# A change to a kernel

A Trainium2 kernel in Tile. Each change is traced through the code before it is run; then its result is given, and at the end why.

## The inputs

From the reference program:

~~~python
D_MODEL = 1024
BATCH = 1
SEQ = 2048
DEPTH = 1
PLE_DIM = 256
MIX_WIDTH = D_MODEL
GDN_WIDTH = MIX_WIDTH // 2
HGRN_WIDTH = MIX_WIDTH - GDN_WIDTH
HEAD_DIM = 128
GDN_HEADS = GDN_WIDTH // HEAD_DIM
HGRN_HEADS = HGRN_WIDTH // HEAD_DIM
CONV_WIDTH = 4
GDN_CHUNK = 64
HGRN_CHUNK = 16
D_FF = 4 * D_MODEL
EPS = 1e-6
OFF_GDN_QKV = 0
OFF_GDN_Z = OFF_GDN_QKV + 3 * GDN_WIDTH
OFF_GDN_A = OFF_GDN_Z + GDN_WIDTH
OFF_GDN_B = OFF_GDN_A + GDN_HEADS
OFF_HG_F = OFF_GDN_B + GDN_HEADS
OFF_HG_I = OFF_HG_F + HGRN_WIDTH
OFF_HG_Q = OFF_HG_I + HGRN_WIDTH
OFF_HG_G = OFF_HG_Q + HGRN_WIDTH
IN_COLS = OFF_HG_G + HGRN_WIDTH
kernel_name = 'hymba_gdn_hgrn2_sandwich_ple'
_drawn_inputs = setup_inputs
def setup_inputs(seed: int = 0) -> dict:
    key = jax.random.key(seed)
    ks = jax.random.split(key, 20)
    f32 = jnp.float32
    nrm = lambda k, shape, scale: scale * jax.random.normal(k, shape, f32)
    gain = lambda k, shape: 1.0 + 0.02 * jax.random.normal(k, shape, f32)
    return {
        'x': jax.random.normal(ks[0], (BATCH, SEQ, D_MODEL), f32),
        'p': jax.random.normal(ks[1], (DEPTH, BATCH, SEQ, PLE_DIM), f32),
        'pre_mix_norm': gain(ks[2], (DEPTH, D_MODEL)),
        'w_in': nrm(ks[3], (DEPTH, D_MODEL, IN_COLS), D_MODEL ** -0.5),
        'gdn_conv': nrm(ks[4], (DEPTH, CONV_WIDTH, 3 * GDN_WIDTH), CONV_WIDTH ** -0.5),
        'gdn_a_log': jnp.log(jax.random.uniform(ks[5], (DEPTH, GDN_HEADS), f32, 1.0, 16.0)),
        'gdn_dt_bias': nrm(ks[6], (DEPTH, GDN_HEADS), 0.1),
        'gdn_norm': gain(ks[7], (DEPTH, HEAD_DIM)),
        'hgrn_lb_logits': nrm(ks[8], (DEPTH, HGRN_WIDTH), 1.0),
        'hgrn_norm': gain(ks[9], (DEPTH, HEAD_DIM)),
        'w_out': nrm(ks[10], (DEPTH, MIX_WIDTH, D_MODEL), MIX_WIDTH ** -0.5),
        'post_mix_norm': gain(ks[11], (DEPTH, D_MODEL)),
        'pre_mlp_norm': gain(ks[12], (DEPTH, D_MODEL)),
        'w_mlp_up': nrm(ks[13], (DEPTH, D_MODEL, D_FF), D_MODEL ** -0.5),
        'w_mlp_down': nrm(ks[14], (DEPTH, D_FF, D_MODEL), D_FF ** -0.5),
        'post_mlp_norm': gain(ks[15], (DEPTH, D_MODEL)),
        'w_ple_proj': nrm(ks[16], (DEPTH, PLE_DIM, D_MODEL), PLE_DIM ** -0.5),
        'ple_norm': gain(ks[17], (DEPTH, D_MODEL)),
        'w_ple_gate': nrm(ks[18], (DEPTH, D_MODEL, D_MODEL), D_MODEL ** -0.5),
    }
def setup_inputs(seed=0):
    import zlib
    import numpy as np
    out = dict(_drawn_inputs(seed))
    spreads = {}
    factors = {'gdn_a_log': 4.188,
     'gdn_dt_bias': 8.0,
     'gdn_norm': 21.2,
     'hgrn_norm': 15.867,
     'post_mix_norm': 10.544,
     'pre_mlp_norm': 14.339,
     'post_mlp_norm': 18.501,
     'ple_norm': 36.394}
    for name, (base, spread) in spreads.items():
        noise = np.random.default_rng([zlib.crc32(name.encode()), seed]).standard_normal(out[name].shape)
        drawn = base * np.exp(spread * noise) if base else spread * noise
        out[name] = __import__('jax').numpy.asarray(drawn.astype(out[name].dtype))
    for name, factor in factors.items():
        out[name] = (out[name] * factor).astype(out[name].dtype)
    return out
~~~

## The kernel

This version passes the check below. Parts that the changes do not touch are left out, as marked.

~~~python
from contextlib import ExitStack
from functools import partial
import numpy as np
import concourse.bass as bass
import concourse.tile as tile
from concourse import mybir
from concourse._compat import with_exitstack
F32 = mybir.dt.float32
F32R = mybir.dt.float32r
BF16 = mybir.dt.bfloat16
U32 = mybir.dt.uint32
AF = mybir.ActivationFunctionType
ALU = mybir.AluOpType
AX = mybir.AxisListType
PSUM = bass.MemoryType.PSUM
DRAM = bass.MemoryType.DRAM
P = 128
T = 2048
D = 1024
KD = D // P
QT = 512
NQ = T // QT
NC = QT // P
FF = 4096
PLE = 256
EPS = 1e-6
LEVELS = (1, 2, 4, 8, 16, 32, 64)
SB = 32
NB = P // SB
GR = P // (NC * NB)
GC = SB // GR
R_PREMIX, R_POSTMIX, R_PREMLP, R_POSTMLP, R_PLE = 0, 8, 16, 24, 32
R_GNORM, R_HNORM, R_LB, R_CONV = 40, 41, 42, 46
N_ROWS = R_CONV + 48
C_IDENT, C_NEG, C_UNIT, C_MASK = 0, 1, 3, 4
N_CONST = C_MASK + len(LEVELS)
OUT_ORDER = ("00 01 02 03 04 05 06 07 17 16 15 12 13 14 10 11 20 21 30 22 31 23 32 24 33 34 25 26 27 35 36 37")
SHARE = 6
TOGETHER = ((1, 7), (1, 6))
OUT_STEPS = (1, 5) + tuple(range(7, 20)) + (29, 31)
OUT_LAST = (1, 5) + tuple(range(6, 19)) + (20, 24)
MLP_STEPS = (1, 7) + tuple(range(9, 27, 2))
AMID_STEPS = (1, 7) + tuple(range(12, 39, 3))
A_STEPS = ((3, 6, 7, 8, 9, 10, 12, 14) + tuple(range(16, 24)) + (24, 26, 28, 30, 32, 34, 36)
           + tuple(o for c in range(38, 54, 4) for o in (c, c + 1.5, c + 2.5))
           + (53, 55, 57, 59, 60, 61, 63, 64))
I_STEPS = (22,)
B_STEPS = (24, 26, 28, 30, 32, 34, 36, 38, 40, 42, 44, 45, 46, 48, 50, 52, 53, 54, 56, 57)
A_AHEAD = (-8, -6)
A_FIRST = (3, 7, 8, 8, 9, 10, 12, 14) + tuple(range(16, 24)) + (24, 26, 29, 32, 34, 36, 37)
A_LAST = (A_STEPS[:16] + (24, 25, 27, 28, 29, 30, 31) + tuple(range(32, 44))
          + (44, 47, 49, 50, 51, 52, 54, 55))
B_LAST = tuple(range(24, 34)) + (35, 36, 37, 39, 41, 42, 43, 44, 46, 47)
LAST = 44
EMBED_STEPS = (tuple(range(2, 14, 2)) + tuple(range(20, 32, 2)) + tuple(range(36, 48, 2)) + tuple(range(52, 60, 2))
# ... lines 56 to 72 left out
def trunk(ctx, tc, x, xT, pT, vecs, w_in, w_ab, gdn_a_log, gdn_dt_bias, w_out, w_up, w_down,
          w_ple, w_gate, consts, out):
    nc = tc.nc
    V, S, G, PE = nc.vector, nc.scalar, nc.gpsimd, nc.tensor
    cp = ctx.enter_context(tc.tile_pool(name="cp", bufs=1))
    ra = ctx.enter_context(tc.tile_pool(name="ra", bufs=10))
    wctx = ctx.enter_context(ExitStack())
    wp = wctx.enter_context(tc.tile_pool(name="wp", bufs=3, side="right"))
    st = ctx.enter_context(tc.tile_pool(name="st", bufs=2))
    sm = ctx.enter_context(tc.tile_pool(name="sm", bufs=3))
    dr = ctx.enter_context(tc.tile_pool(name="dr", bufs=1, space=DRAM))
    pm = ctx.enter_context(tc.tile_pool(name="pm", bufs=2, space=PSUM))
    pp = ctx.enter_context(tc.tile_pool(name="pp", bufs=4, space=PSUM))
    ph = pp
    po = ctx.enter_context(tc.tile_pool(name="po", bufs=2, space=PSUM))
    def bank(name, pool=None):
        return (pool or pm).tile([P, QT], F32, tag="ps", name=name)
    def blk(c):
        return slice(c * P, (c + 1) * P)
    mixers = ctx.enter_context(ExitStack())
    cm = mixers.enter_context(tc.tile_pool(name="cm", bufs=1))
    cst = cm.tile([P, N_CONST, P], F32, name="cst")
    rows = cp.tile([N_ROWS, P], F32, name="rows")
    dec = cp.tile([4, 2], F32, name="dec")
    ident = cst[:, C_IDENT, :]
    negm = cst[:, C_NEG : C_NEG + 2, :]
    unit = cst[:, C_UNIT, :].rearrange("p (g i) -> p g i", i=SB)
    mask = [cst[:, C_MASK + n, : P if n else P // 2] for n in range(len(LEVELS))]
    cols = cp.tile([P, N_ROWS], F32, name="cols")
    ple_w = cp.tile([P, KD], F32, name="ple_w")
    def col(r):
        return cols[:, r : r + 1]
    lg = cols[:, R_LB : R_LB + 4]
    bounds = cp.tile([P, 5, 4], F32, name="bounds")
    lb, lb1, ha, hna, hb = (bounds[:, i] for i in range(5))
    nexpa = cp.tile([4, 1], F32, name="nexpa")
    def vectors():
        ps = bank("ps_rows", pp)
# ... lines 111 to 123 left out
    mhalf = cp.tile([P, NC], F32, name="mhalf")
    V.memset(mhalf, -0.5)
    one = cm.tile([P, P], F32, name="one")
    ones = cp.tile([P, P], F32R, name="ones")
    V.memset(one, 1.0)
    V.tensor_copy(ones, one)
    def rsqrt(v):
        G.tensor_tensor(v, v, mhalf, ALU.pow)
    def split(t, eng, raw):
        S.activation(t[:, 0], raw, AF.Copy)
        eng.tensor_tensor(t[:, 1], raw, t[:, 0], ALU.subtract)
    def weights(name, src, k=KD):
        w = wp.tile([P, 2, k, P], F32R, tag="whl", name=f"w_{name}")
        raw = wp.tile([P, k, P], F32, tag="raw", name=f"raw_{name}", bufs=2)
        nc.sync.dma_start(raw, src)
        split(w, G, raw)
        return w
    cached, sumd = {}, {}
    def keep(key, w):
        c = dr.tile([P, 2 * KD * P], F32, name=f"cache_{key}")
        nc.sync.dma_start(c, w.bitcast(F32).rearrange("p h k n -> p (h k n)"))
        cached[key] = c
    def reload(key, name):
        w = wp.tile([P, 2, KD, P], F32R, tag="whl", name=f"w_{name}")
        nc.sync.dma_start(w.bitcast(F32).rearrange("p h k n -> p (h k n)"), cached[key])
        return w
    def gemm(ps, terms):
        n = len(terms)
        for i, (a, b) in enumerate(terms):
            PE.matmul(ps, a, b, start=i == 0, stop=i == n - 1)
    def project(ps, w, xt):
        terms = []
        for k, xk in enumerate(xt):
            terms += [(w[:, 0, k, :], xk[:, 0, :]), (w[:, 0, k, :], xk[:, 1, :]), (w[:, 1, k, :], xk[:, 0, :])]
        gemm(ps, terms)
    def operand(pool, src, name, scale=None, rsb=None, raw=None, stage=None):
        if raw is None:
            raw = stage.tile([P, QT], F32, tag="ld", name=f"raw_{name}", bufs=2)
            nc.sync.dma_start(raw, src)
        if scale is not None:
            V.scalar_tensor_tensor(raw, raw, scale, rsb, ALU.mult, ALU.mult)
        t = pool.tile([P, 2, QT], F32R, tag="ring", name=name)
        split(t, V, raw)
        return t
    def plain(t):
        return t[:, 1].bitcast(F32)
    def split_in_place(t):
        S.activation(t[:, 0], plain(t), AF.Copy)
        V.tensor_tensor(t[:, 1], plain(t), t[:, 0], ALU.subtract)
    pair, turns = [False], [0]
    def squares(acc, src, k, name, eng=V):
        if acc is None:
            acc = st.tile([P, QT], F32, tag="acc", name=f"acc_{name}", bufs=3)
            S.activation(acc, src, AF.Square)
        else:
            turns[0] += 1
            if pair[0] and turns[0] % 2:
                sq = st.tile([P, QT], F32, tag="late", name=f"sq_{name}_{k}")
            else:
                sq = st.tile([P, QT], F32, tag="sq", name=f"sq_{name}_{k}", bufs=1)
# ... lines 184 to 186 left out
    def spread(m, name):
        rd = dr.tile([1, QT], F32, name=f"rd_{name}")
        nc.sync.dma_start(rd.rearrange("o (p n) -> (o p) n", n=NC), m)
        return rd
    def spread_load(rd, name, pool=None, tag="rsb", bufs=2):
        rsb = (pool or st).tile([P, QT], F32, tag=tag, name=f"rsb_{name}", bufs=bufs)
        nc.sync.dma_start(rsb, rd.broadcast_to([P, QT]))
        return rsb
    def row_norm(acc, scale, eps, name):
        out = []
        for _ in norm_steps(acc, scale, eps, name, out.append):
            pass
        return out[0]
    def tok(q):
        return slice(q * QT, (q + 1) * QT)
    mixd = [[dr.tile([P, QT], F32, name=f"mixd{q}_{k}") for k in range(KD)] for q in range(NQ)]
    h1d = [[dr.tile([P, QT], F32, name=f"h1d{q}_{k}") for k in range(KD)] for q in range(NQ)]
    h2d = [[dr.tile([P, QT], F32, name=f"h2d{q}_{k}") for k in range(KD)] for q in range(NQ)]
    ed = [[dr.tile([P, QT], F32, name=f"ed{q}_{k}") for k in range(KD)] for q in range(NQ)]
    yod = {q: [dr.tile([P, QT], F32, name=f"yod{q}_{d}") for d in range(KD)] for q in (0, 2, 3)}
    ple_r = [None] * NQ
    def norm_steps(acc, scale, eps, name, done, pool=None):
        hl = st.tile([P, 2, QT], F32R, tag="hl", name=f"hl_{name}", bufs=1)
        split(hl, V, acc)
        yield
        ps = bank(f"nrm_{name}", pool or pp)
# ... lines 213 to 216 left out
        sd = dr.tile([1, QT], F32, name=f"sd_{name}")
        nc.sync.dma_start(sd, row)
        yield
        m = sm.tile([P, NC], F32, tag="m", name=f"m_{name}")
# ... lines 221 to 225 left out
        rd = dr.tile([1, QT], F32, name=f"rd_{name}")
        nc.sync.dma_start(rd.rearrange("o (p n) -> (o p) n", n=NC), m)
        done(rd)
    def stage_ple(i, name):
        raw = wp.tile([P, KD, P], F32, tag="raw", name=f"raw_{name}", bufs=2)
        nc.sync.dma_start(raw.rearrange("p (d k) n -> p d k n", k=2),
                          w_ple[4 * i : 4 * i + 4].rearrange("d p k n -> p d k n"))
        def ready(eng):
            w = wp.tile([P, 2, KD, P], F32R, tag="whl", name=f"w_{name}")
            for half in range(2):
                sl = slice(half * KD // 2, (half + 1) * KD // 2)
                split(w[:, :, sl], eng, raw[:, sl])
            return w
        return ready
    def embed_tile(q, d, w, pt, accs, pool, bufs):
        ps = bank(f"mme_{q}_{d}")
        project(ps, w[:, :, 2 * (d % 4) : 2 * (d % 4) + 2], pt)
        e = pool.tile([P, QT], F32, tag="ld", name=f"e{q}_{d}", bufs=bufs)
        S.activation(e, ps, AF.Copy)
        accs[q] = squares(accs[q], ps, d, f"e{q}")
        return lambda: nc.sync.dma_start(ed[q][d], e)
    ctx.enter_context(tc.manual_schedule(engines={mybir.EngineType.PE}))
    x_r, xts, accs = {}, {0: []}, {0: None, 1: None}
    turn, second = [0], []
    def next_pool():
        turn[0] += 1
        return ra if (turn[0] - 1) % 28 < 10 else second[0]
    xin = {}
    def mix_operands(q):
        xin[q] = []
        for k in range(KD):
            t = next_pool().tile([P, 2, QT], F32R, tag="ring", name=f"mixT{q}_{k}")
            nc.sync.dma_start(plain(t), mixd[q][k])
            split_in_place(t)
            xin[q].append(t)
            yield
# ... lines 262 to 272 left out
    def ready_at(n):
        return 0 if n < 3 else sorted(last_use[:n])[n - 3] + 1
    def stage_at(n):
        return 0 if n < 4 else ready_at(n - 2) + 1
    def stage_out(n):
        staged_out[n] = wp.tile([P, KD, P], F32, tag="raw", name=f"raw_out{n}", bufs=2)
        nc.sync.dma_start(staged_out[n], w_out[tile_of[n]])
    def ready_out(n):
        ready[n] = wp.tile([P, 2, KD, P], F32R, tag="whl", name=f"w_out{n}")
        split(ready[n], V, staged_out.pop(n))
    def ready_halves(n):
        ready[n] = wp.tile([P, 2, KD, P], F32R, tag="whl", name=f"w_out{n}")
        raw = staged_out.pop(n)
        for sl in (slice(0, KD // 2), slice(KD // 2, KD)):
            split(ready[n][:, :, sl], V, raw[:, sl])
            yield
    clock, agenda = [0], {}
    def tick():
        for gen in agenda.pop(clock[0], ()):
            next(gen, None)
        clock[0] += 1
    def half():
        for gen in agenda.pop(clock[0] - 0.5, ()):
            next(gen, None)
    with ExitStack() as ectx:
        es = ectx.enter_context(tc.tile_pool(name="es", bufs=1))
        with tc.manual_schedule(engines={mybir.EngineType.SP, mybir.EngineType.Activation, mybir.EngineType.DVE}):
            ple0 = stage_ple(0, "plea0")
            praw = [es.tile([P, 2, QT], F32, name=f"praw{q}") for q in range(2)]
            nc.sync.dma_start(praw[0], pT[:, tok(0)].rearrange("(k p) t -> p k t", p=P))
            rows4 = x[tok(0), :].rearrange("(p c) d -> p c d", c=NC)
            xs = es.tile([P, NC, D], F32, name="xs")
# ... lines 305 to 312 left out
            xraw = es.tile([P, KD, QT], F32, name="xraw")
            def load_xraw(ks):
                for k in ks:
                    nc.sync.dma_start(xraw[:, k : k + 2],
                                      xT[k * P : (k + 2) * P, tok(0)].rearrange("(k p) t -> p k t", p=P))
# ... lines 318 to 320 left out
            ss = sm.tile([P, NC], F32, tag="ss", name="ss_x0")
# ... lines 322 to 341 left out
            def scale_x(k):
                if k < KD:
                    V.scalar_tensor_tensor(xraw[:, k], xraw[:, k], col(R_PREMIX + k), rsb, ALU.mult, ALU.mult)
            def put_x():
                k = len(xts[0])
                xts[0].append(operand(ra, None, f"xt0_{k}", raw=xraw[:, k]))
# ... lines 348 to 359 left out
    with mixers as mctx:
        mp = mctx.enter_context(tc.tile_pool(name="mp", bufs=1))
        m2 = mctx.enter_context(tc.tile_pool(name="m2", bufs=2))
        def flat(t):
            return t.rearrange("p a b -> p (a b)")
        def mt(name, tag, bufs=1, shape=(P, NC, P)):
            return mp.tile(list(shape), F32, tag=tag, name=name, bufs=bufs)
        hist = mp.tile([P, 12, 3], F32, name="hist")
        bound = mp.tile([P, 12, 3], F32, name="bound")
        V.memset(bound, 0.0)
        um = {lev: mp.tile([P, NC // 2, P], F32, name=f"um{lev}") for lev in (5, 6)}
        part = {lev: mp.tile([P, NC // 2, P], F32, name=f"part{lev}") for lev in (5, 6)}
        xt_full = mp.tile([P, NC, P], F32, name="xt_full")
# ... lines 373 to 375 left out
        for h in range(8):
            s0 = mp.tile([P, P], F32, tag=f"S{h}", name=f"S{h}_0", bufs=2)
            G.memset(s0, 0.0)
            state[h] = s0
        def x_scale(q):
            ss2 = sm.tile([P, 2, NC], F32, tag="ss2", name=f"ss2_x{q}")
            rows4 = x[tok(q), :].rearrange("(p c) d -> p c d", c=NC)
            halves, loaded = [(c, a) for c in range(NC) for a in range(2)], []
            for i in range(len(halves) + 1):
                if i < len(halves):
                    c, a = halves[i]
                    t = m2.tile([P, QT], F32, tag="ld", name=f"xs{q}_{c}_{a}", bufs=2)
# ... lines 388 to 394 left out
            ss = sm.tile([P, NC], F32, tag="ss", name=f"ss_x{q}")
# ... lines 396 to 400 left out
        def stage(name, src, k=KD):
            raw = wp.tile([P, k, P], F32, tag="raw", name=f"raw_{name}", bufs=2)
            nc.sync.dma_start(raw, src)
            def ready():
                w = wp.tile([P, 2, k, P], F32R, tag="whl", name=f"w_{name}")
                split(w, V, raw)
                return w
            return ready
        gb = mt("gb", "gb", 1, (36, QT))
        V.memset(gb, 0.0)
        def decays(ps, q):
            sp = m2.tile([4, QT], F32, tag="tmp", name=f"sp_{q}")
            se = m2.tile([4, QT], F32, tag="th", name=f"se_{q}")
# ... lines 414 to 423 left out
            gd = dr.tile([4, QT], F32, name=f"gd{q}")
# ... lines 425 to 435 left out
            gcol = sm.tile([P, NC, 36], F32, tag="gcol", name=f"gcol_{q}", bufs=2)
# ... lines 437 to 439 left out
        def boundary():
            w = cols[:, R_CONV : R_CONV + 36].rearrange("p (t j) -> p t j", t=3)
            V.tensor_tensor(bound, hist, w[:, 0, :, None].broadcast_to([P, 12, 3]), ALU.mult)
            for tap, n in ((1, 2), (2, 1)):
                t = sm.tile([P, 12, n], F32, tag="bt", name=f"bt{tap}", bufs=1)
                V.tensor_tensor(t, hist[:, :, tap:], w[:, tap, :, None].broadcast_to([P, 12, n]), ALU.mult)
                V.tensor_tensor(bound[:, :, :n], bound[:, :, :n], t, ALU.add)
        def conv_silu(ps, j, name, tag, bufs, back):
            acc = m2.tile([P, QT], F32, tag="tmp", name=f"acc_{name}")
# ... lines 449 to 454 left out
            y = m2.tile([P, QT], F32, tag=tag, name=f"y_{name}", bufs=bufs)
            def last():
                if back:
                    S.activation(even(y), even(acc), AF.Silu)
                    S.activation(odd(y), odd_back(acc), AF.Silu)
                else:
                    S.activation(y, acc, AF.Silu)
            call(clock[0] + 1, last)
            return y
        def by_pair(t):
            return t.rearrange("p (n two) i -> p n two i", two=2)
        def odd_back(t):
            return t.rearrange("p (n two b i) -> p n two b i", two=2, b=NB, i=SB)[:, :, 1, ::-1]
        def odd(t):
            return t.rearrange("p (n two b i) -> p n two b i", two=2, b=NB, i=SB)[:, :, 1]
        def even(t):
            return t.rearrange("p (n two i) -> p n two i", two=2, i=P)[:, :, 0]
        def turned(src, name, pool=None):
            ps = bank(f"t_{name}", pool)
            for c in range(NC):
                PE.transpose(ps[:, blk(c)], src[:, blk(c)], ident)
            return ps
        def gate(ps, name):
            zt = m2.tile([P, QT], F32, tag="zt", name=f"zt_{name}", bufs=4)
            S.activation(zt, ps, AF.Silu)
            return zt
        def finish(q, h, pso, zt, extra, eps, n):
            og = st.tile([P, QT], F32, tag="late", name=f"og_{n}")
            sq = st.tile([P, QT], F32, tag="acc", name=f"osq_{n}", bufs=3)
# ... lines 484 to 494 left out
            nc.sync.dma_start(mixd[q][h], og)
        halves = [slice(0, P // 2), slice(P // 2, P)]
        def rows_of(g):
            return slice(g * SB, (g + 1) * SB)
        def gdn_mixer(q, h, live):
            n = f"g{q}_{h}"
            gf = mt(f"gf_{n}", "gf")
            nc.sync.dma_start(flat(gf), decay[q][0][h : h + 1, :].broadcast_to([P, QT]))
            yield
            gcol = decay[q][1]
            gc = gcol[:, :, h : h + 1].rearrange("p c o -> p (c o)")
            beta = gcol[:, :, 32 + h : 33 + h].rearrange("p c o -> p (c o)")
            cd = sm.tile([P, NC], F32, tag="cd", name=f"cd_{n}")
            both = sm.tile([P, 2, NC], F32, tag="tail", name=f"tail_{n}")
# ... lines 509 to 514 left out
            ncc = sm.tile([P, NC], F32, tag="cc", name=f"cc_{n}")
# ... lines 516 to 522 left out
            ssk = sm.tile([P, NC], F32, tag="ssk", name=f"ssk_{n}")
            rk = sm.tile([P, NC], F32, tag="rk", name=f"rk_{n}")
            inv = sm.tile([P, NC], F32, tag="inv", name=f"inv_{n}")
            psk = turned(kT, f"k{n}", pp)
            ktail = mt(f"kt_{n}", "ktail", 2)
            for c in range(NC):
                junk = m2.tile([P, P], BF16, tag="jk", name=f"jk_{n}_{c}")
# ... lines 530 to 543 left out
            q2 = m2.tile([P, QT], F32, tag="q2", name=f"q2_{n}")
# ... lines 545 to 562 left out
            ud = dr.tile([NC, NB, SB, SB], F32, name=f"ud_{n}")
# ... lines 564 to 605 left out
            xd = dr.tile([NC, NB, SB, SB], F32, name=f"xd_{n}")
            nc.sync.dma_start(xd.rearrange("c b (g j) i -> (c b g) (j i)", g=GR), flat(xs))
            yield
            xt = mt(f"xt_{n}", "xt", 1, (P, NC, P // 2))
            xn = mt(f"xn_{n}", "xn", 1, (P, NC, P // 2))
            G.memset(xn, 0.0)
            for g in range(NB):
                nc.sync.dma_start(xn[rows_of(g), :, rows_of(g % 2)], xd[:, g].rearrange("c j i -> j c i"))
            yield
            V.transpose(flat(xt), flat(xn))
            yield
            def pairs(out, lhsT, rhs):
                for p in range(2):
                    PE.matmul(out[:, p], lhsT[:, p], rhs[:, p], start=True, stop=True)
            def two(t):
                return t.rearrange("p (n two) i -> p n (two i)", two=2)
            def pair_bank(name):
                return bank(f"{name}_{n}", pp)[:, : QT // 2].rearrange("p (a i) -> p a i", a=2)
            def ends(t):
                return bass.AP(t.tensor, t.offset, [list(t.ap[0]), [P, 2], [3 * SB, 2], [1, SB]])
            def half_bank(name):
                return bank(f"{name}_{n}", pp)[:, : QT // 4].rearrange("p (a i) -> p a i", a=2)
            psp = half_bank("psp5")
            pairs(psp, um[5], ends(xn))
            for g in range(NB):
                S.activation(part[5][rows_of(g), :, rows_of(g ^ 1)], psp[rows_of(g), :, rows_of(0 if g % 2 else 1)],
                             AF.Copy)
            yield
            psx, pst = half_bank("psx5"), half_bank("pst5")
            pairs(psx, two(xt), ends(part[5]))
            pairs(pst, part[5], two(xt)[:, :, SB : 3 * SB])
            for g, to in ((1, 0), (2, 1)):
                V.tensor_copy(by_pair(xn)[rows_of(g), :, g // 2, rows_of(to)], psx[rows_of(g), :, rows_of(to)])
            for g in range(NB):
                S.activation(two(xt)[rows_of(g), :, rows_of(1 + g % 2)], pst[rows_of(g), :, rows_of(g % 2)], AF.Copy)
            yield
            psp = pair_bank("psp6")
            pairs(psp, um[6], two(xn))
            for a in range(2):
                S.activation(part[6][halves[1 - a], :, halves[a]], psp[halves[1 - a], :, halves[a]], AF.Copy)
            yield
            psd = pair_bank("psd6")
            pairs(psd, part[6], two(xt))
            xf = by_pair(xt_full)
            for a in range(2):
                S.activation(xt_full[halves[a], :, halves[a]], xt[halves[a]], AF.Copy)
            for a in range(2):
                S.activation(xf[halves[a], :, a, halves[1 - a]], psd[halves[a], :, halves[a]], AF.Copy)
            yield
            pso = bank(f"pso_{n}", po)
            for c in range(NC):
                s = state[h]
                psa = bank(f"psa_{n}_{c}", pp)[:, :P]
                PE.matmul(psa, kT[:, blk(c)], s, start=True, stop=True)
                r = m2.tile([P, P], F32, tag="r", name=f"r_{n}_{c}", bufs=1)
# ... lines 661 to 664 left out
                w = m2.tile([P, P], F32, tag="w", name=f"w_{n}_{c}")
# ... lines 666 to 669 left out
                s2 = mp.tile([P, P], F32, tag=f"S{h}", name=f"S_{n}_{c}", bufs=2)
# ... lines 671 to 676 left out
        def side(t, n, s, late):
            h = n // 2
            return bass.AP(t.tensor, t.offset + (s if late else 0),
                           [list(t.ap[0]), [h - s if late else h + s, 2], [2 * s, h // (2 * s)], [1, s]])
        def side_of_chunks(t, s, late):
            return bass.AP(t.tensor, t.offset + (s if late else 0),
                           [list(t.ap[0]), [QT // 2 - s if late else QT // 2 + s, 2], [P, 2], [2 * s, P // (2 * s)], [1, s]])
        def fold(dst, src, func, scale=1.0):
            for odd in range(2):
                t = src.rearrange("p (n two t) -> p n two t", two=2, t=P)[:, :, odd]
                S.activation(dst[:, odd * QT // 2 : (odd + 1) * QT // 2].rearrange("p (n t) -> p n t", t=P),
                             t[:, :, ::-1] if odd else t, func, scale=scale)
        def hgrn_mixer(q, h, live):
            n = f"h{q}_{h}"
            f, qk, v, zt = (live.pop(x) for x in ("f", "qk", "v", "z"))
            qq, k = qk[:, 0], qk[:, 1]
            att = mt(f"att_{n}", "att")
            columns_of = flat(att)
            both = mt(f"hb_{n}", "hkt", 1, (P, 2, QT // 2))
            g = mt(f"gg_{n}_0", "gg0", 1, (P, QT // 2))
            fv = f.rearrange("p (n two) -> p n two", two=2)
            own = columns_of[:, : QT // 2]
            def by_half(t, s):
                return t.rearrange("p (a n s) -> p a n s", a=2, s=s)
            S.activation(by_half(both[:, 0], 1), side(qq, QT, 1, True), AF.Copy)
            V.tensor_tensor(by_half(own, 1), side(qq, QT, 1, False), side(k, QT, 1, False), ALU.mult)
            V.tensor_tensor(side(k, QT, 1, False), side(k, QT, 1, False), side(f, QT, 1, True), ALU.mult)
            V.tensor_tensor(g, fv[:, :, 0], fv[:, :, 1], ALU.mult)
            V.tensor_tensor(side(qq, QT, 1, False), side(qq, QT, 1, False), side(f, QT, 1, False), ALU.mult)
            V.tensor_tensor(side(qq, QT, 1, True), side(qq, QT, 1, True), by_half(g, 1), ALU.mult)
            yield
            S.activation(by_half(both[:, 1], 2), side(qq, QT, 2, True), AF.Copy)
            yield
            for lev, s in enumerate(LEVELS):
                if lev == 0:
                    continue
                nb = QT // s
                m = nb // 4
                if lev == 1:
                    ps0 = bank(f"at_{n}_d", ph)[:, : QT // 2]
                    PE.matmul(ps0, one, own, start=True, stop=True)
                    ps1 = bank(f"at_{n}_{lev}", ph).rearrange("p (c n) -> p c n", c=NC)
                    for c in range(NC):
                        PE.matmul(ps1[:, c, :], k[:, blk(c)], both[:, :, c * P // 2 : (c + 1) * P // 2],
                                  start=True, stop=True)
                    chunks = ps1.rearrange("p (a b) n -> p a b n", a=2)
                    eye = bass.AP(ident.tensor, ident.offset, [list(ident.ap[0]), [1, 2], [0, 2], [2, P // 2], [1, 1]])
                    V.tensor_tensor(side_of_chunks(columns_of, 1, False),
                                    ps0.rearrange("p (a b n s) -> p a b n s", a=2, b=2, s=1), eye, ALU.mult)
                    V.tensor_tensor(side_of_chunks(columns_of, 1, True), chunks[:, :, :, : P // 2, None],
                                    mask[0][:, None, None, :, None].broadcast_to([P, 2, 2, P // 2, 1]), ALU.mult)
                    ps = chunks[:, :, :, P // 2 :]
                else:
                    ps = bank(f"at_{n}_{lev}", ph)[:, : QT // 2].rearrange("p (a b n) -> p a b n", a=2, b=2)
                    for c in range(2):
                        queries = bass.AP(qq.tensor, qq.offset + c * P + s,
                                          [list(qq.ap[0]), [QT // 2 - s, 2], [2 * s, P // (2 * s)], [1, s]])
                        PE.matmul(ps[:, :, c, :], keys[:, blk(c)], queries, start=True, stop=True)
                late, early = (side(g, nb, 1, x).broadcast_to([P, 2, m, s]) for x in (True, False))
                V.tensor_tensor(side(k, QT, s, False), side(k, QT, s, False), late, ALU.mult)
                if 2 * s < P:
                    keys = m2.tile([P, QT // 2], F32, tag="keys", name=f"keys_{n}_{lev}")
                    S.activation(keys.rearrange("p (n a s) -> p a n s", a=2, s=2 * s), side(k, QT, 2 * s, False), AF.Copy)
                V.tensor_tensor(side(qq, QT, s, True), side(qq, QT, s, True), early, ALU.mult)
                V.copy_predicated(side_of_chunks(columns_of, s, True),
                                  mask[lev].rearrange("p (a n s) -> p a n s", a=2, s=s).bitcast(U32)[:, :, None]
# ... lines 743 to 753 left out
            s3 = mp.tile([P, NC - 1, P], F32, tag="Sx", name=f"Sx_{n}")
            s = [state[4 + h]] + [s3[:, c] for c in range(NC - 1)]
            s.append(mp.tile([P, P], F32, tag=f"S{4 + h}", name=f"S_{n}", bufs=2))
# ... lines 757 to 773 left out
        def to_k(ps, q, h, g, b):
            g["k"] = conv_silu(ps, 4 + h, f"kg{q}_{h}", "kT", 2, True)
        def to_q(ps, q, h, g, b):
            g["q"] = conv_silu(ps, h, f"qg{q}_{h}", "qT", 2, False)
        def to_v(ps, q, h, g, b):
            g["v"] = conv_silu(ps, 8 + h, f"vg{q}_{h}", "vT", 1, True)
        def to_z(ps, q, h, g, b):
            g["z"] = gate(ps, f"zg{q}_{h}")
        def to_f(ps, q, h, g, b):
            n = f"h{q}_{h}"
            th = m2.tile([P, QT], F32, tag="th", name=f"th_{n}")
            fold(th, ps, AF.Tanh, 0.5)
            f = m2.tile([P, QT], F32, tag="f", name=f"f_{n}", bufs=1)
            qk = m2.tile([P, 2, QT], F32, tag="qk", name=f"qk_{n}")
            S.activation(f, th, AF.Identity, scale=ha[:, h : h + 1], bias=hb[:, h : h + 1])
            S.activation(qk[:, 1], th, AF.Identity, scale=hna[:, h : h + 1], bias=ha[:, h : h + 1])
            b["f"], b["qk"] = f, qk
        def to_i(ps, q, h, g, b):
            iT = m2.tile([P, QT], F32, tag="tmp", name=f"iT_h{q}_{h}")
            fold(iT, ps, AF.Copy)
            b["i"] = iT
        def turn_i(q, h, b):
            n = f"h{q}_{h}"
            v = m2.tile([P, NC, P], F32, tag="v", name=f"v_{n}", bufs=2)
            S.activation(flat(v), turned(b.pop("i"), f"i{n}", ph), AF.Copy)
            b["v"] = v
            yield
        def to_hq(ps, q, h, g, b):
            fold(b["qk"][:, 0], ps, AF.Silu)
        def to_hg(ps, q, h, g, b):
            b["z"] = gate(ps, f"gh{q}_{h}")
        KINDS = ((4, to_k), (0, to_q), (12, to_z), (8, to_v), (16, to_f), (20, to_i), (24, to_hq), (28, to_hg))
        decay = {}
        works = []
        def at(t, gen, offsets):
            for o in offsets:
                agenda.setdefault(t + o, []).append(gen)
        def call(t, fn):
            def once():
                fn()
                yield
            at(t, once(), (0,))
        STEPS = SPT = 3
# ... lines 817 to 838 left out
        def early_outs():
            for j, (q, d) in enumerate(order):
# ... lines 841 to 854 left out
                y = m2.tile([P, QT], F32, tag="ld", name=f"yo{q}_{d}", bufs=2)
# ... lines 856 to 861 left out
        def stage_work(j):
            if j < len(works) and works[j][3] == 0:
                staged[j] = stage(works[j][0], works[j][2])
        def split_work(j):
            if j < len(works):
                split_w[j] = staged.pop(j)() if j in staged else reload(works[j][1], works[j][0])
        def keep_work(j):
            if works[j][3] == 0:
                keep(works[j][1], split_w[j])
        def load_x(q):
            rsb = spread_load(x_r[q], f"x{q}", m2, "rsx", 1)
            raws = {}
            def load(k):
                raws[k] = m2.tile([P, QT], F32, tag="ld", name=f"raw_xt{q}_{k}", bufs=2)
                nc.sync.dma_start(raws[k], xT[blk(k), tok(q)])
            def scale(k):
                V.scalar_tensor_tensor(raws[k], raws[k], col(R_PREMIX + k), rsb, ALU.mult, ALU.mult)
            def ready(k):
                t = ra.tile([P, 2, QT], F32R, tag="ring", name=f"xt{q}_{k}")
                split(t, V, raws.pop(k))
                xts[q].append(t)
# ... lines 883 to 886 left out
            for k in (2, 4):
                t = wp.tile([P, 2, QT], F32, tag="raw", name=f"raw_xt{q}_{k}", bufs=2)
# ... lines 889 to 903 left out
        def down_sums(g):
            a = [wp.tile([P, 2, QT], F32, tag="raw", name=f"wd{g}_{i}", bufs=2) for i in range(2)]
# ... lines 906 to 915 left out
            for i, names in enumerate((("2", "3"), ("4", "1"))):
                c = dr.tile([P, 2 * QT], F32, name=f"sumd{g}_{i}")
# ... lines 918 to 965 left out
    ctx.enter_context(tc.tile_pool(name="pad", bufs=1)).tile([P, 48], F32, name="pad")
    second.append(ctx.enter_context(tc.tile_pool(name="rb", bufs=18, reuse_waits="tile")))
    f2 = ctx.enter_context(tc.tile_pool(name="f2", bufs=1, reuse_waits="tile"))
    octx = ctx.enter_context(ExitStack())
    tp = octx.enter_context(tc.tile_pool(name="tp", bufs=2, reuse_waits="tile"))
    beat = [0]
    def later(gen, offsets):
        for o in offsets:
            agenda.setdefault(clock[0] + o, []).append(gen)
    def mm(ps, a, b, start, stop):
        if beat[0] % 8 == 0:
            tick()
        beat[0] += 1
        PE.matmul(ps, a, b, start=start, stop=stop)
    def product(ps, w, xt, start=True, stop=True):
        terms = []
        for wk, xk in zip(w, xt):
            terms += [(wk[0], xk[:, 0, :]), (wk[0], xk[:, 1, :]), (wk[1], xk[:, 0, :])]
        n = len(terms)
        for i, (a, b) in enumerate(terms):
            mm(ps, a, b, start and i == 0, stop and i == n - 1)
    def columns(*tiles):
        return [(t[:, 0, k, :], t[:, 1, k, :]) for t in tiles for k in range(t.shape[2])]
    def ytile(name):
        return f2.tile([P, QT], F32, tag="y", name=name, bufs=16)
    def late(src, name):
        t = st.tile([P, QT], F32, tag="late", name=name)
        nc.sync.dma_start(t, src)
        return t
    h1_r = [None] * NQ
    def rstd_steps(acc, scale, eps, name, done, pool=None, home=None, wait=False):
        hl = st.tile([P, 2, QT], F32R, tag="hl", name=f"hl_{name}", bufs=1)
        split(hl, V, acc)
        yield
        ps = bank(f"nrm_{name}", pool or pp)
        PE.matmul(ps, ones, hl[:, 0, :], start=True, stop=False)
        PE.matmul(ps, ones, hl[:, 1, :], start=False, stop=True)
        r = home() if home else st.tile([P, QT], F32, tag="rsb", name=f"r_{name}", bufs=2)
        t = st.tile([P, QT], F32, tag="sq", name=f"rr_{name}", bufs=1)
# ... lines 1005 to 1014 left out
    def row_of(rows, q):
        def store(r):
            rows[q] = dr.tile([1, QT], F32, name=f"row{len(kept_rows)}")
            kept_rows.append(rows[q])
            nc.sync.dma_start(rows[q], r[0:1, :])
        return store
# ... lines 1021 to 1040 left out
    def residual_by_dma(q, ys, rsb, skip, gain, dst, name, sums):
        total, lag = None, 5
        for d in range(KD + lag):
            yield
            if d < KD:
                V.scalar_tensor_tensor(ys[d], ys[d], col(gain + d), rsb, ALU.mult, ALU.mult)
                G.dma_start(ys[d], skip(d), accum_op=ALU.add)
            if d >= lag:
                total = squares(total, ys[d - lag], d - lag, f"{sums}{q}")
                nc.sync.dma_start(dst[d - lag], ys[d - lag])
        yield
        return total
    def normed(q, ys, acc, skip, gain, dst, name, sums=None, pool=None):
        rd = []
        yield from rstd_steps(acc, 1.0 / D, EPS, f"{name}{q}", rd.append, pool)
        if name == "o":
            total = yield from residual_by_dma(q, ys, rd[0], skip, gain, dst, name, sums)
        else:
            total = yield from residual(q, lambda d: ys[d], rd[0], skip, gain, dst, name, sums)
        if sums is not None:
            yield from rstd_steps(total, 1.0 / D, EPS, f"{sums}{q}", partial(h1_r.__setitem__, q), pool,
                                  lambda: tp.tile([P, QT], F32, tag="rsn", name=f"rn{q}"))
    o_r = {}
    def passed(q):
        rsb = spread_load(o_r[q], f"po{q}")
        def y_of(d):
            y = ytile(f"yp{q}_{d}")
            nc.sync.dma_start(y, yod[q][d])
            return y
        total = yield from residual(q, y_of, rsb, lambda d: xT[blk(d), tok(q)], R_POSTMIX, h1d[q], "p", "h")
        yield from rstd_steps(total, 1.0 / D, EPS, f"h{q}", row_of(h1_r, q), po, wait=True)
    def run(gen):
        for _ in gen:
            pass
    tops = {}
    def moving(half, n, k, raw):
        x = next_pool().tile([P, 2, QT], F32R, tag="ring", name=f"t{n}_{half}_{k}")
        split(x, V, raw)
        tops[half][n].append(x)
    def start_operands(half):
        tops[half] = {n: [] for n in ("11", "3", "1", "2", "21", "4", "22")}
    first_b = {}
    def early_operands():
        start_operands(0)
        for k in range(KD // 2):
            for n, kk in (("11", k), ("21", k + KD // 2)):
                b = first_b[kk] = ytile(f"be_{kk}")
                nc.sync.dma_start(b, h1d[0][kk])
                V.scalar_tensor_tensor(b, b, col(R_PREMLP + kk), h1_r[0], ALU.mult, ALU.mult)
                moving(0, n, k, b)
                yield
# ... lines 1092 to 1142 left out
    def once(make):
        kept = []
        def get():
            if not kept:
                kept.append(make())
            return kept[0]
        return get
    prep, x = None, {}
    def u_block(n, t, raw):
        x[n] = t
        split(t.rearrange("p h k n -> p h (k n)"), V, raw)
    def two_blocks(*them):
        w = wp.tile([P, 2, KD, P], F32R, tag="whl", name=f"w_u{them[0][0]}")
        halves = [w[:, :, : KD // 2], w[:, :, KD // 2 :]]
        for t, it in zip(halves, them):
            if it:
                u_block(it[0], t, it[1])
        return halves[1]
# ... lines 1161 to 1166 left out
    def load_back():
        for j in finished:
            yield
            q, d = order[j]
            made[q][d] = ytile(f"yo{q}_{d}")
            nc.sync.dma_start(made[q][d], yod[q][d])
# ... lines 1173 to 1176 left out
    for j, (q, d) in enumerate(order):
# ... lines 1178 to 1185 left out
        if j == len(order) - 5:
            u_raw = [wp.tile([P, 2, QT], F32, tag="raw", name=f"u_raw{i}", bufs=2) for i in range(2)]
# ... lines 1188 to 1221 left out
        y = ytile(f"yo{q}_{d}") if q < 2 else tp.tile([P, QT], F32, tag="stg", name=f"yo{q}_{d}")
# ... lines 1223 to 1234 left out
    u_block("4", wp.tile([P, 2, KD // 2, P], F32R, tag="raw", name="w_u4", bufs=2), s4)
# ... lines 1236 to 1238 left out
    ctx.enter_context(tc.manual_schedule(engines={mybir.EngineType.SP}))
    bp, blocks = [ctx.enter_context(tc.tile_pool(name="b2", bufs=2, reuse_waits="tile"))], [0]
    def turn_block(shape, dtype, name):
        n, blocks[0] = blocks[0], blocks[0] + 1
        return bp[0 if n % 10 < 2 else 1].tile(shape, dtype, tag="blk", name=name)
    def block(name):
        return turn_block([P, 2, KD // 2, P], F32R, name)
    NG = FF // P // 2
    def up_weights(half, g, x):
# ... lines 1248 to 1254 left out
        yield
        def to(k, raw):
            x[k] = block(f"wu{k}_{n}")
            split(x[k].rearrange("p h k n -> p h (k n)"), V, raw)
# ... lines 1259 to 1277 left out
    STRASSEN_DOWN = True
    hidd = {}
    def keep_hidden(half, g, n, t):
        hidd[half, n, g] = dr.tile([P, QT], F32, name=f"hid{n}_{half}_{g}")
        nc.sync.dma_start(hidd[half, n, g], t)
    def down_quadrant(i, j, g):
        return w_down[blk(g + NG * j), i * D // 2 : (i + 1) * D // 2]
# ... lines 1285 to 1299 left out
    stored = []
    def up(half, g, x, between, together=False):
        n = f"{half}_{g}"
        t = tops[half]
        c = {}
        def add(new, old, ps):
            if old != new:
                c[new] = ytile(f"u{new}_{n}")
            V.tensor_tensor(c[new], c[old], ps, ALU.add)
# ... lines 1309 to 1354 left out
    if STRASSEN_DOWN:
        DOWN = (("11", "11"), ("12", "21"), ("2", "2"), ("3", "3"), ("22", "4"), ("1", "1"), ("4", "22"))
    else:
        DOWN = (("11", "11"), ("12", "21"), ("21", "11"), ("22", "21"), ("11", "12"), ("12", "22"), ("21", "12"),
                ("22", "22"))
    ND = len(DOWN) * NG
    LOOK = 4
# ... lines 1362 to 1380 left out
    def down_pairs(half):
        for j in range(LOOK):
            down_pair(half, j)
            yield
# ... lines 1385 to 1388 left out
        def close(s, tiles):
            for d, t in enumerate(tiles):
                acc[s] = squares(acc[s], t, f"{len(y)}_{d}", f"y{qs[s]}", G)
        def end(s, pool):
            ys = y["11"] + y["21"] if s == 0 else y["12"] + y["22"]
            later(normed(qs[s], ys, acc[s], lambda d, q=qs[s]: h1d[q][d], R_POSTMLP, h2d[qs[s]], "y", pool=pool),
                  MLP_STEPS if s else AMID_STEPS)
        def copies(ps, n):
            y[n] = [ytile(f"y{n}_{half}_{d}") for d in range(4)]
            for t, b in zip(y[n], ps):
                S.activation(t, b, AF.Copy)
        def sums(ps, n, m):
            new = y[m] if n == m else [ytile(f"y{n}_{half}_{d}") for d in range(4)]
            for t, u, b in zip(new, y[m], ps):
                V.tensor_tensor(t, u, b, ALU.add)
            y[n] = new
# ... lines 1405 to 1452 left out
    def gate_operands(q):
        xin[q] = []
        for k in range(KD):
            t = next_pool().tile([P, 2, QT], F32R, tag="ring", name=f"h2T{q}_{k}")
            nc.sync.dma_start(plain(t), h2d[q][k])
            split_in_place(t)
            xin[q].append(t)
            yield
    gated = {}
    def gate_weights(half, d):
        if d >= KD:
            half, d = half + 1, d - KD
        if half > 1:
            return
        gated[half, d] = []
        for k in range(2):
            raw = ytile(f"rg_{half}_{d}_{k}")
            nc.sync.dma_start(raw.rearrange("p (k n) -> p k n", n=P), w_gate[d][:, k * KD // 2 : (k + 1) * KD // 2])
            t = block(f"wg_{half}_{d}_{k}")
            split(t.rearrange("p h k n -> p h (k n)"), V, raw)
            gated[half, d].append(t)
    def first_gates():
        for d in range(2):
            gate_weights(0, d)
            yield
# ... lines 1478 to 1482 left out
    bp.append(ctx.enter_context(tc.tile_pool(name="bp", bufs=8, side="right", reuse_waits="tile")))
    run(gen)
    x = nxt
    def late_embedding(qs):
        views = lambda t: t.rearrange("p h (k n) -> p h k n", n=P)
        w, pts = [], {q: [] for q in qs}
        def get(name, to, src):
            raw = ytile(f"raw_{name}")
            nc.sync.dma_start(raw.rearrange("p (d k n) -> p d k n", k=2, n=P) if to is w else raw, src)
            to.append(next_pool().tile([P, 2, QT], F32R, tag="ring", name=name))
            split(to[-1], V, raw)
# ... lines 1494 to 1557 left out
    def embedded(q, d, rsb):
        t = turn_block([P, 2, QT], F32, f"eg{q}_{d}")
        nc.sync.dma_start(t[:, 0], ed[q][d])
        V.scalar_tensor_tensor(t[:, 0], t[:, 0], ple_w[:, d : d + 1], rsb, ALU.mult, ALU.mult)
        return t
# ... lines 1563 to 1614 left out
def tiles(w):
    k, n = w.shape
    return w.reshape(k // P, P, n // P, P).transpose(2, 1, 0, 3)
def kernel(x, p, pre_mix_norm, w_in, gdn_conv, gdn_a_log, gdn_dt_bias, gdn_norm, hgrn_lb_logits,
# ... lines 1619 to 1639 left out
    for name, v in given:
        v = np.ascontiguousarray(v)
        arrays[f"in_{name}_dram"] = v
        args.append(nc.dram_tensor(f"in_{name}_dram", v.shape, mybir.dt.from_np(v.dtype),
                                   kind="ExternalInput").ap())
    args.append(nc.dram_tensor("out_0_dram", (D, T), F32, kind="ExternalOutput").ap())
# ... lines 1646 to 1650 left out
~~~

## The check

Each version is built for the chip and then run in the instruction-level simulator with its race detector on. The run must end, and the outputs must be finite and agree with the reference within bounds. A version can fail by a data race, a semaphore race, a deadlock, NaN or inf, wrong values, a read of memory that it has not written, or a refusal by the build. The simulator fills memory that was never written with NaN and refuses most reads of bytes that still belong to an earlier tile. Tile gives a tile its slot at its first write; tiles of one tag take their slots in the order in which the code first writes them, while other ready work may be reordered; a deadlock over slots is found when the kernel is built. The race detector takes semaphore waits and drains, with what follows from them, as order. Queue order serves between TensorE's matmuls and transposes, except in the row-tile case below; on another engine it does not order a compute instruction's write after an earlier compute instruction's read, whatever the distance. It also counts as data races, when nothing orders them, two engines on one PSUM bank and 32-partition quadrant, reads included; two matmuls from different row tiles of one tiling mode into one bank and quadrant; and two Pool instructions in which different Q7 cores both read or both write the same 16 partitions, the cores being counted from each operand's start partition. A wait on an engine's compute instruction covers its earlier compute instructions. Most reads of SBUF or PSUM bytes last written under another tensor's name are refused, padding included.

## Change 1, to the kernel above

~~~diff
--- before.py
+++ after.py
@@ -82,14 +82,16 @@
     sm = ctx.enter_context(tc.tile_pool(name="sm", bufs=3))
     dr = ctx.enter_context(tc.tile_pool(name="dr", bufs=1, space=DRAM))
     pm = ctx.enter_context(tc.tile_pool(name="pm", bufs=2, space=PSUM))
-    pp = ctx.enter_context(tc.tile_pool(name="pp", bufs=4, space=PSUM))
-    ph = pp
     po = ctx.enter_context(tc.tile_pool(name="po", bufs=2, space=PSUM))
     def bank(name, pool=None):
         return (pool or pm).tile([P, QT], F32, tag="ps", name=name)
     def blk(c):
         return slice(c * P, (c + 1) * P)
     mixers = ctx.enter_context(ExitStack())
+    pp = mixers.enter_context(tc.tile_pool(name="pp", bufs=3, space=PSUM))
+    ph = pp
+    at_all = mixers.enter_context(tc.tile_pool(name="pa", bufs=1, space=PSUM)).tile([P, QT], F32, name="at_all")
+    V.memset(at_all, 0.0)
     cm = mixers.enter_context(tc.tile_pool(name="cm", bufs=1))
     cst = cm.tile([P, N_CONST, P], F32, name="cst")
     rows = cp.tile([N_ROWS, P], F32, name="rows")
@@ -496,6 +498,8 @@
         halves = [slice(0, P // 2), slice(P // 2, P)]
         def rows_of(g):
             return slice(g * SB, (g + 1) * SB)
+        def strip(g, out, lhsT, rhs):
+            PE.matmul(out, lhsT, rhs, start=True, stop=True, tile_position=(0, g * SB))
         def gdn_mixer(q, h, live):
             n = f"g{q}_{h}"
             gf = mt(f"gf_{n}", "gf")
@@ -614,38 +618,46 @@
             yield
             V.transpose(flat(xt), flat(xn))
             yield
-            def pairs(out, lhsT, rhs):
+            def in_halves(out, lhsT, rhs, other):
                 for p in range(2):
-                    PE.matmul(out[:, p], lhsT[:, p], rhs[:, p], start=True, stop=True)
+                    for g in range(NB):
+                        to = halves[g // 2 ^ other]
+                        strip(g, out[rows_of(g), p, to], lhsT[:, p, rows_of(g)], rhs[:, p, to])
             def two(t):
                 return t.rearrange("p (n two) i -> p n (two i)", two=2)
             def pair_bank(name):
                 return bank(f"{name}_{n}", pp)[:, : QT // 2].rearrange("p (a i) -> p a i", a=2)
-            def ends(t):
-                return bass.AP(t.tensor, t.offset, [list(t.ap[0]), [P, 2], [3 * SB, 2], [1, SB]])
             def half_bank(name):
                 return bank(f"{name}_{n}", pp)[:, : QT // 4].rearrange("p (a i) -> p a i", a=2)
             psp = half_bank("psp5")
-            pairs(psp, um[5], ends(xn))
+            for p in range(2):
+                for g in range(NB):
+                    strip(g, psp[rows_of(g), p, rows_of(1 - g % 2)], um[5][:, p, rows_of(g)],
+                          two(xn)[:, p, rows_of(0 if g % 2 else NB - 1)])
             for g in range(NB):
                 S.activation(part[5][rows_of(g), :, rows_of(g ^ 1)], psp[rows_of(g), :, rows_of(0 if g % 2 else 1)],
                              AF.Copy)
             yield
             psx, pst = half_bank("psx5"), half_bank("pst5")
-            pairs(psx, two(xt), ends(part[5]))
-            pairs(pst, part[5], two(xt)[:, :, SB : 3 * SB])
+            for p in range(2):
+                for g in range(NB):
+                    strip(g, pst[rows_of(g), p, rows_of(g % 2)], part[5][:, p, rows_of(g)],
+                          two(xt)[:, p, rows_of(1 + g % 2)])
+                for g in (1, 2):
+                    strip(g, psx[rows_of(g), p, rows_of(g - 1)], two(xt)[:, p, rows_of(g)],
+                          part[5][:, p, rows_of(0 if g == 1 else NB - 1)])
             for g, to in ((1, 0), (2, 1)):
                 V.tensor_copy(by_pair(xn)[rows_of(g), :, g // 2, rows_of(to)], psx[rows_of(g), :, rows_of(to)])
             for g in range(NB):
                 S.activation(two(xt)[rows_of(g), :, rows_of(1 + g % 2)], pst[rows_of(g), :, rows_of(g % 2)], AF.Copy)
             yield
             psp = pair_bank("psp6")
-            pairs(psp, um[6], two(xn))
+            in_halves(psp, um[6], two(xn), 1)
             for a in range(2):
                 S.activation(part[6][halves[1 - a], :, halves[a]], psp[halves[1 - a], :, halves[a]], AF.Copy)
             yield
             psd = pair_bank("psd6")
-            pairs(psd, part[6], two(xt))
+            in_halves(psd, part[6], two(xt), 0)
             xf = by_pair(xt_full)
             for a in range(2):
                 S.activation(xt_full[halves[a], :, halves[a]], xt[halves[a]], AF.Copy)
@@ -715,10 +727,13 @@
                 if lev == 1:
                     ps0 = bank(f"at_{n}_d", ph)[:, : QT // 2]
                     PE.matmul(ps0, one, own, start=True, stop=True)
-                    ps1 = bank(f"at_{n}_{lev}", ph).rearrange("p (c n) -> p c n", c=NC)
+                    near = [slice(j * SB // 2, (j + 1) * SB // 2) for j in range(NB)]
+                    ps1 = at_all.rearrange("p (c n) -> p c n", c=NC)
                     for c in range(NC):
-                        PE.matmul(ps1[:, c, :], k[:, blk(c)], both[:, :, c * P // 2 : (c + 1) * P // 2],
-                                  start=True, stop=True)
+                        for j in range(NB):
+                            strip(j, ps1[rows_of(j), c].rearrange("p (l n) -> p l n", l=2)[:, :, near[j]],
+                                  k[:, c * P + j * SB : c * P + (j + 1) * SB],
+                                  both[:, :, c * P // 2 : (c + 1) * P // 2][:, :, near[j]])
                     chunks = ps1.rearrange("p (a b) n -> p a b n", a=2)
                     eye = bass.AP(ident.tensor, ident.offset, [list(ident.ap[0]), [1, 2], [0, 2], [2, P // 2], [1, 1]])
                     V.tensor_tensor(side_of_chunks(columns_of, 1, False),
@@ -727,11 +742,23 @@
                                     mask[0][:, None, None, :, None].broadcast_to([P, 2, 2, P // 2, 1]), ALU.mult)
                     ps = chunks[:, :, :, P // 2 :]
                 else:
-                    ps = bank(f"at_{n}_{lev}", ph)[:, : QT // 2].rearrange("p (a b n) -> p a b n", a=2, b=2)
+                    ps = at_all[:, lev % 2 * QT // 2 : (lev % 2 + 1) * QT // 2].rearrange("p (a b n) -> p a b n", a=2, b=2)
                     for c in range(2):
-                        queries = bass.AP(qq.tensor, qq.offset + c * P + s,
-                                          [list(qq.ap[0]), [QT // 2 - s, 2], [2 * s, P // (2 * s)], [1, s]])
-                        PE.matmul(ps[:, :, c, :], keys[:, blk(c)], queries, start=True, stop=True)
+                        start = qq.offset + c * P + s
+                        if 2 * s == P:
+                            queries = bass.AP(qq.tensor, start, [list(qq.ap[0]), [QT // 2 - s, 2], [1, s]])
+                            PE.matmul(ps[:, :, c, :], keys[:, blk(c)], queries, start=True, stop=True)
+                            continue
+                        for j in range(NB):
+                            out = ps[rows_of(j), :, c, near[j]]
+                            if s < SB:
+                                queries = bass.AP(qq.tensor, start + j * SB, [
+                                    list(qq.ap[0]), [QT // 2 - s, 2], [2 * s, SB // (2 * s)], [1, s]])
+                            else:
+                                out = ps[rows_of(j), j % 2, c, rows_of(j // 2)]
+                                queries = bass.AP(qq.tensor, start + j % 2 * (QT // 2 - s) + j // 2 * 2 * s,
+                                                  [list(qq.ap[0]), [1, s]])
+                            strip(j, out, keys[:, c * P + j * SB : c * P + (j + 1) * SB], queries)
                 late, early = (side(g, nb, 1, x).broadcast_to([P, 2, m, s]) for x in (True, False))
                 V.tensor_tensor(side(k, QT, s, False), side(k, QT, s, False), late, ALU.mult)
                 if 2 * s < P:
@@ -963,6 +990,7 @@
                 tick()
             outs.close()
             nc.sync.dma_start(*held_y.pop())
+    pp = ctx.enter_context(tc.tile_pool(name="pq", bufs=4, space=PSUM))
     ctx.enter_context(tc.tile_pool(name="pad", bufs=1)).tile([P, 48], F32, name="pad")
     second.append(ctx.enter_context(tc.tile_pool(name="rb", bufs=18, reuse_waits="tile")))
     f2 = ctx.enter_context(tc.tile_pool(name="f2", bufs=1, reuse_waits="tile"))
~~~

### Trace

1. Hunks in order.
 - Pools: `pp` drops from 4 to 3 PSUM banks and moves into `mixers`. A pool `pa` with one bank holds `at_all`, set to 0.0 by VectorE.
 - `strip(g, ...)` is added: a matmul with `tile_position=(0, g * SB)`.
 - `gdn_mixer`: the full matmuls of levels 5 and 6 become 32-column strips that write only some blocks of `psp5`, `psx5`, `pst5`, `psp6` and `psd6`.
 - `hgrn_mixer` level 1: `ps1` becomes `at_all`, written in strips.
 - Later levels: `ps` is half of `at_all`, chosen by `lev % 2`. Strips serve s = 4 to 32, and s = 64 stays full.
 - After the mixers: `pp` is rebound to the 4-bank pool `pq`.

2. Banks. Before: 2 + 4 + 2 = 8. During the mixers: pm 2, po 2, pp 3, pa 1, so 8. After `with mixers as mctx` ends, pa and pp go and pq takes 4: 2 + 2 + 4 = 8. They were the last PSUM pools opened, and close in reverse order. PSUM has 8 banks, so it fits.

3. Does a helper keep the closed `pp`? `bank(f"nrm_{name}", pool or pp)` sits in closures over a local of `trunk`, so it reads the rebound name when run. `ph` serves only mixer code. In `norm_steps` the bank is taken after one yield and a row leaves by `sd` before the next; the read lies in 213-216, left out. No printed line carries a pp bank across the end of the mixers.

4. Can three pp slots deadlock? HGRN level 1 held two pp banks and now holds one, `ps0`. GDN level 5 holds `psx` and `pst`, two. The first write order of those is now `pst` then `psx`, both before the readers, so with 3 slots neither waits on a reader behind it in PE order. The recurrence shows `psa` read into `r` before later work. Lines 530 to 605 and 661 to 676 are left out. Nothing printed has four tiles whose first reader needs a later matmul.

5. Are strips legal? lhsT is [128, 32] from SBUF partition 0, giving row 0. Outputs start at partition 32g, giving column 32g. The Trainium skill's TensorE page requires the position to match those starts, at 0/32/64/96, and all four match. K = 128 uses every row, so all strips have one row tile. The PSUM page's hazard is between different row tiles; here only column tiles differ. Queue order thus serves between them.

6. Does `start=True` in one strip destroy another's result? It clears written bits over bank × quadrant, not data. Each strip is a whole group (start and stop), so nothing accumulates later. For g = 0, the p = 1 strip clears the bits of p = 0 but leaves its values.

7. Level 5 `psp`. Old rhs `ends(xn)`: block 0 in columns 0-31, block 3 in 32-63. The read takes `rows_of(0 if g % 2 else 1)`. New writes go to `rows_of(1 - g % 2)`: g=0 → 32-63 from block 3, g=1 → 0-31 from block 0, g=3 → 0-31 from block 0. Every read block is written with the same product.

8. `pst`: the old rhs was blocks 1 and 2, read at `rows_of(g % 2)`; the new rhs is `rows_of(1 + g % 2)` into the same place. `psx`: reads are (rows 1, columns 0-31) and (rows 2, columns 32-63); writes are g=1 → `rows_of(0)` from block 0 and g=2 → `rows_of(1)` from block 3. Rows 0 and 3 of `psx` are never written, and never read. Writes into `xn` and `xt` come after these matmuls in code, so Tile orders the overwrite.

9. Level 6: `halves[g // 2 ^ other]` parses as (g//2) ^ other. With other=1, g=0,1 write half 1 and g=2,3 half 0; the reads `psp[halves[1 - a], :, halves[a]]` match. With other=0, g=0,1 write half 0 and g=2,3 half 1, matching `psd[halves[a], :, halves[a]]`. No NaN is read.

10. HGRN level 1. Partition = key position in the 128 chunk. Columns are l × 64 compact late queries. For s=1 and s=2 each 32 positions contribute 16 compact queries, so `near[j]` = 16j..16j+15 is precisely the block of keys 32j..32j+31. Output [32,2,16], rhs [128,2,16]. The reversed second half keeps its blocks, so it holds there too.

11. Level 1 then multiplies all of `chunks[:, :, :, : P // 2]` by `mask[0]`. Off-strip elements were not just written. On the first trip they are the memset's zeros; later they are zeros or finite products under the same tile name. Pairs lie inside a 32 block, so the mask must be zero off-strip; zero × finite is 0. The mask values are filled in left-out lines; a pair mask is what the s=1 algorithm requires.

12. Middle levels. `keys` is laid "(n a s)": partition n·2s + a·s + i. For s=4, j=1, c=1: queries start at offset 128+4+32 = 164, step 8, four blocks of 4, and the reversed half starts 252 further at 416 = 256+128+32. That is the late side of block 1 in both halves. The 2·4·4 = 32 elements fit output [2,16]. For s=16: one run of 16 per half, 32 elements. Correct.

13. s=32: j=3, c=0: key partitions 96-127 are n=1, a=1. Output is a=1, columns 32-63. Queries start at 32 + 224 + 64 = 320 = 256 + 64, the late side of reversed block 1. j=2: 32 + 64 = 96, the forward late side. Both are right. The a=1 columns of j=2 stay stale, but its keys are a=0, and `mask[lev]`, by which `copy_predicated` takes elements, must be zero there. s=64: the full matmul has 2·64 columns, as the old pattern had.

14. Is sharing `at_all` a race? lev 2 writes columns 0-255 while lev 1's predicated copy may still read the bank from VectorE. It is one tile, so Tile's same-bank tracking puts a wait between the two engines. Within a level, matmuls and readers come with no printed yield between, so interleaved generators cannot swap contents. PE's wait is on readers needing only earlier PE work: no cycle. Lev 3 uses 256-511, lev 6 uses 0-255, all 512 columns being inside the memset.

15. Weighing: every block read is written by its strip or covered by the memset. The riskiest new access is level 1's full read of `at_all` off the strips, closed by `V.memset(at_all, 0.0)` and the finite stale products under `mask[0]`. Residual risk lies in the smaller `pp` over the left-out GDN lines, and in builder acceptance of fp32 strips, on which the Trainium skill does not say more. The forecast is that this version passes.

Verdict before the run: it passes the check (chance of passing: 84 in 100).

### Result

The version passed the check. It also gave the right result on a Trainium2 chip.

## Why change 1 passed

A near version read memory that it had not written, or went out of bounds:

~~~text
RuntimeError: Attempt to read data for psum tensor at_h0_0_d_1246 (id: 37) accessed memory that's potentially conflicting with
  - kk_g0_0_0_894 (line 89, id: 27)
~~~

From that version to this one (the hunks that bear on the fault; 5 others are left out):

~~~diff
--- before.py
+++ after.py
@@ -91,4 +89,8 @@
         return slice(c * P, (c + 1) * P)
     mixers = ctx.enter_context(ExitStack())
+    pp = mixers.enter_context(tc.tile_pool(name="pp", bufs=3, space=PSUM))
+    ph = pp
+    at_all = mixers.enter_context(tc.tile_pool(name="pa", bufs=1, space=PSUM)).tile([P, QT], F32, name="at_all")
+    V.memset(at_all, 0.0)
     cm = mixers.enter_context(tc.tile_pool(name="cm", bufs=1))
     cst = cm.tile([P, N_CONST, P], F32, name="cst")
@@ -726,9 +727,7 @@
                 if lev == 1:
                     ps0 = bank(f"at_{n}_d", ph)[:, : QT // 2]
+                    PE.matmul(ps0, one, own, start=True, stop=True)
                     near = [slice(j * SB // 2, (j + 1) * SB // 2) for j in range(NB)]
-                    for j in range(NB):
-                        strip(j, ps0[rows_of(j)].rearrange("p (c n) -> p c n", c=NC)[:, :, near[j]], one[:, :SB],
-                              own.rearrange("p (c n) -> p c n", c=NC)[:, :, near[j]])
-                    ps1 = bank(f"at_{n}_{lev}", ph).rearrange("p (c n) -> p c n", c=NC)
+                    ps1 = at_all.rearrange("p (c n) -> p c n", c=NC)
                     for c in range(NC):
                         for j in range(NB):
@@ -738,12 +737,11 @@
                     chunks = ps1.rearrange("p (a b) n -> p a b n", a=2)
                     eye = bass.AP(ident.tensor, ident.offset, [list(ident.ap[0]), [1, 2], [0, 2], [2, P // 2], [1, 1]])
-                    V.copy_predicated(side_of_chunks(columns_of, 1, False), eye.bitcast(U32),
-                                      ps0.rearrange("p (a b n s) -> p a b n s", a=2, b=2, s=1))
-                    V.copy_predicated(side_of_chunks(columns_of, 1, True),
-                                      mask[0].bitcast(U32)[:, None, None, :, None].broadcast_to([P, 2, 2, P // 2, 1]),
-                                      chunks[:, :, :, : P // 2, None])
+                    V.tensor_tensor(side_of_chunks(columns_of, 1, False),
+                                    ps0.rearrange("p (a b n s) -> p a b n s", a=2, b=2, s=1), eye, ALU.mult)
+                    V.tensor_tensor(side_of_chunks(columns_of, 1, True), chunks[:, :, :, : P // 2, None],
+                                    mask[0][:, None, None, :, None].broadcast_to([P, 2, 2, P // 2, 1]), ALU.mult)
                     ps = chunks[:, :, :, P // 2 :]
                 else:
-                    ps = bank(f"at_{n}_{lev}", ph)[:, : QT // 2].rearrange("p (a b n) -> p a b n", a=2, b=2)
+                    ps = at_all[:, lev % 2 * QT // 2 : (lev % 2 + 1) * QT // 2].rearrange("p (a b n) -> p a b n", a=2, b=2)
                     for c in range(2):
                         start = qq.offset + c * P + s
~~~

The easiest place to break was level 1 of `hgrn_mixer`: its reads span all 128 partitions and all columns, while strip j writes only rows 32j to 32j+31 and 16 of each 64 compact columns. The near version wrote `ps0` (`at_{n}_d`, a rotating `pp` bank) that way, then read all of it with `V.copy_predicated`. Its message names `at_h0_0_d_1246`, with bytes last written as `kk_g0_0_0_894`. A predicate does not narrow what counts as read. The deciding rule is the stated check: bytes last written under another tensor's name are refused; the message shows it applied.

Here `PE.matmul(ps0, one, own, start=True, stop=True)` fills all 256 columns that are read. The strip-written `ps1` had the same gap in the near version, unreached by that run; it is now `at_all`, one tile never reallocated, fully covered by `V.memset(at_all, 0.0)`. Off-strip elements are therefore zeros or earlier finite products under the same name. The multiply by `mask[0]`, or the predicate at later levels, drops them, provided that the masks are zero there; their fill is left out. Inside `gdn_mixer` the strips still use rotating banks, but the readers of `psp`, `psx`, `pst` and `psd` take exactly the written blocks.

The trace in hindsight. The forecast was right. Step 11 decided it, with steps 7 to 9 for the GDN banks: it asked who wrote the off-strip elements before the full-width read and named the memset. The numbers in steps 12 and 13 recount: 164, 416 and 320, and 32 elements per strip. Step 11 inferred the mask values from left-out lines, and step 4 could not see lines of both mixers. The result settles that the build takes the fp32 strips, that three `pp` banks do not deadlock, and that the masked stale values do no harm; the chip run agrees on the values.

To carry over. When a full matmul into a rotating PSUM bank is cut into column strips, compare each reader's rows and columns with the strips' union, counting predicated or masked reads in full. If a read is wider, look for a writer of the rest under the same tile name.
